# A change to a kernel

A Trainium2 kernel in raw Bass. Each change is traced through the code before it is run; then its result is given, and at the end why.

## The inputs

From the reference program:

~~~python
D_MODEL = 2048
BATCH = 1
SEQ = 256
DEPTH = 1
BLOCK = 128
N_BRANCH = 4
BRANCH_W = D_MODEL // 4
A_HEADS = 4
A_HD = BRANCH_W // (2 * A_HEADS)
B_WIDTH = BRANCH_W
B_BLOCKS = 8
B_CONV = 4
B_C = 8.0
C_HEADS = 4
C_HD = BRANCH_W // C_HEADS
D_HEADS = 8
D_KV = 2
D_GROUP = D_HEADS // D_KV
D_HD = BRANCH_W // D_HEADS
WINDOW = 128
D_FF = -(-8 * D_MODEL // (3 * 256)) * 256
IN_SIZES = (
    2 * A_HEADS * A_HD, 2 * A_HEADS * A_HD, 2 * A_HEADS * A_HD,
    B_WIDTH, B_WIDTH,
    C_HEADS * C_HD, C_HEADS * C_HD, C_HEADS * C_HD, C_HEADS,
    D_HEADS * D_HD, D_KV * D_HD, D_KV * D_HD,
    N_BRANCH * D_MODEL,
)
IN_COLS = sum(IN_SIZES)
RMS_EPS = 1e-6
NEG_INF = -1e30
HEAD_DIM = 128
N_MEM = 256
GRID_W = 64
DIL_PAIRS = ((128, 1), (512, 4), (2048, 16))
A_HEADS_PER_GROUP = 2
A_HEADS_2 = A_HEADS_PER_GROUP * len(DIL_PAIRS)
A_BLOCK = 64
B_Q_HEADS = 6
B_KV_HEADS = 2
B_QBLOCK = 128
ROPE_THETA = 10000.0
N_BRANCH_2 = 3
REL_BUCKETS = 32
REL_MAX_DIST = 1024
def setup_inputs(seed=0):
    out = dict(first_inputs(seed))
    for name, value in second_inputs(seed + 1).items():
        if name != "x":
            out[name + "_2"] = value
    return out
def setup_inputs(seed=0):
    import zlib
    import numpy as np
    out = dict(_drawn_inputs(seed))
    spreads = {}
    factors = {'b_gate': 8.0,
     'diff_lk1': 3.684,
     'diff_lq2': 3.863,
     'diff_subln': 5.655,
     'lru_ba': 8.0,
     'lru_bx': 8.0,
     'swa_sinks': 8.0,
     'norm_ffn': 3.802,
     'g_mix_2': 5.373,
     'g_qa_2': 8.0,
     'g_ka_2': 8.0,
     'g_qb_2': 8.0,
     'g_kb_2': 8.0,
     'g_mem_2': 8.0,
     'g_qc_2': 8.0,
     'g_kc_2': 8.0,
     'g_ffn_2': 8.0}
    for name, (base, spread) in spreads.items():
        noise = np.random.default_rng([zlib.crc32(name.encode()), seed]).standard_normal(out[name].shape)
        drawn = base * np.exp(spread * noise) if base else spread * noise
        out[name] = jnp.asarray(drawn.astype(out[name].dtype))
    for name, factor in factors.items():
        out[name] = (out[name] * factor).astype(out[name].dtype)
    return out
~~~

## The kernel

This version passes the check below. Parts that the changes do not touch are left out, as marked.

~~~python
import math
from contextlib import ExitStack
import numpy as np
import concourse.bass as bass
from concourse import mybir
F32 = mybir.dt.float32
F32R = mybir.dt.float32r
BF16 = mybir.dt.bfloat16
ALU = mybir.AluOpType
ACT = mybir.ActivationFunctionType
AX = mybir.AxisListType.X
P = 128
SEQ = 256
D = 2048
KT = D // P
BW = 512
NB = D // BW
D_FF = 5632
FF_PARTS = (6, 5)
CHUNK_KT = 4
HALF_KT = 2
RAW_SLOTS, PART_SLOTS = 3, 4
AHEAD = 3
# ... lines 24 to 26 left out
KB = 1024
SPANS = ((0, P), (P, 3 * P))
class Block:
    def __init__(self, label, name, b, k0, kn, cols, left, frees=1):
        self.label, self.name, self.b, self.k0, self.kn, self.cols = label, name, b, k0, kn, cols
        self.left, self.frees = left, frees
def stream_plan():
    full = lambda label, name, b, left, **kw: Block(label, name, b, 0, KT, BW, left, **kw)
    plan = [full(f"keep{b}", "w_in", b, "u") for b in range(5)]
# ... lines 36 to 42 left out
    def ffn(mark, gate, up, down, left):
        blocks, block = [], 0
# ... lines 45 to 54 left out
    for n, (y, tiles) in enumerate((("y_cross", 4), ("y_gqa", 6), ("y_dil", 2))):
# ... lines 56 to 63 left out
        self.blocks = stream_plan()
        self.at = {b.label: i for i, b in enumerate(self.blocks)}
        self.chunks, self.halves, self.last_half = [], [], []
# ... lines 67 to 81 left out
class Lanes:
    def __init__(self):
        self.movers, self.tasks, self.made, self.took = [], [], {}, []
    def step(self):
        for lane in (self.movers, self.tasks):
            while lane:
                piece = lane[0]
                if piece[2] > 0:
                    piece[2] -= 1
                    piece[3] += 1
                    break
                try:
                    piece[2] = (next(piece[1]) or 1) - 1
                    piece[3] += 1
                    break
                except StopIteration:
                    lane.remove(piece)
                    self.took.append((piece[0], piece[3]))
    def active(self, name):
        return any(piece[0] == name for lane in (self.movers, self.tasks) for piece in lane)
    def finish(self, name):
        while self.active(name):
            self.step()
    def mover(self, name, part):
        self.movers.append([name, part, 0, 0])
    def task(self, name, part):
        self.tasks.append([name, part, 0, 0])
# ... lines 109 to 113 left out
    def until(self, left, k):
        while self.made.get((left, k), 0) < parts_of(left):
            assert self.movers or self.tasks, (left, k)
            self.step()
# ... lines 118 to 150 left out
ROTATE = Steps("lo_a", "lo_b", "lo", "hi_a", "hi_b", "hi")
HEAD_RUNS = {"kc": [("kc", 0, 0, 4)], "qc": [("qc", 0, 0, 4)], "qb": [("qb", 0, 0, 4)],
             "kb": [("qb", 4, 0, 2), ("kb", 0, 2, 4)], "a0": [("qa", 0, 0, 4)],
# ... lines 154 to 159 stand in the diff
    return 2 if left == "y_dil" else 1
def turn_steps(j, left):
    return 2 if j == NB - 1 and left in ("m", "m2", "v", "v2") else 4
def walk(plan, lanes, stream, evacuate, part):
    def mover(name, *args):
        lanes.mover(name, part(name.split(":")[0], *args))
    def task(name, *args):
        lanes.task(name, part(name.split(":")[0], *args))
# ... lines 168 to 186 left out
    def residual(blocks, kind, left=None, gain=None):
# ... lines 188 to 194 left out
    def ffn(mark, left, gain):
        block = 0
        for half, n in enumerate(FF_PARTS):
            for j in range(n):
                gate, up = plan[f"{mark}gate{block + j}"], plan[f"{mark}up{block + j}"]
                stream(gate)
                if j:
                    lanes.finish(f"hidden_move:{mark}{half}{j - 1}")
                evacuate("ffn_gate", gate, mark, block + j)
                stream(up)
                evacuate("ffn_up", up, gate, mark, block + j)
                mover(f"hidden_move:{mark}{half}{j}", up, f"{mark}hidden{half}", j, block + j)
            last = half == len(FF_PARTS) - 1
# ... lines 208 to 217 stand in the diff
            stream(plan["keep_misc"])
# ... lines 219 to 226 stand in the diff
            task("lru")
        if b == 5:
            task("win")
    task("fox")
    mixing("", 4, ("lru", "diff", "win", "fox"))
    residual([f"out{j}" for j in range(NB)], "out", "v", 1)
    soon("ffn_rows:f1", "f1", at=1)
    task("memory")
# ... lines 235 to 260 left out
class Memory:
    def __init__(self, nc, ctx):
        self.nc = nc
        self.at = (nc.sbuf_base + 31) // 32 * 32
        x, raw = self.region(16 * KB), self.region(RAW_SLOTS * 8 * KB)
        hi, lo = self.region(PART_SLOTS * 4 * KB), self.region(PART_SLOTS * 4 * KB)
        u, r, q = self.region(32 * KB), self.region(48 * KB), self.region(48 * KB)
        spot = self.spot
        self.resid = spot("resid", x, 0, [2, D])
        self.raw = spot("raw", raw, 0, [RAW_SLOTS, CHUNK_KT * BW])
        self.w_hi = spot("w_hi", hi, 0, [PART_SLOTS, HALF_KT * BW], F32R)
        self.w_lo = spot("w_lo", lo, 0, [PART_SLOTS, HALF_KT * BW], F32R)
        self.ident, self.diag_mask = self.small("ident", [P]), self.small("diag_mask", [P])
# ... lines 274 to 284 left out
        self.left = {}
        for name, base, kb, tiles in (("u", u, 0, KT), ("v", u, 0, KT), ("u2", u, 0, KT), ("v2", u, 0, KT),
                                      ("m", r, 0, KT), ("m2", r, 0, KT), ("f1hidden0", r, 0, 24),
                                      ("f1hidden1", r, 0, 24), ("f2hidden0", r, 0, 24), ("f2hidden1", r, 0, 24),
                                      ("mem", q, 8, KT), ("y_lru", q, 24, 4), ("y_diff", q, 32, 4),
                                      ("y_win", q, 40, 4), ("y_fox", r, 40, 4), ("y_cross", q, 36, 4),
                                      ("y_gqa", q, 24, 6), ("y_dil", q, 44, 2)):
# ... lines 292 to 301 left out
        self.keep = (self.lxT, self.lgT, self.aqT, self.akT, self.av, self.dqT, self.cqT, self.ckT, self.cv)
# ... lines 303 to 311 left out
        self.work, self.work2, self.xc = (spot("lru_work", q, 16, [4, SEQ]), spot("lru_work2", q, 20, [4, SEQ]),
                                          spot("xc", q, 24, [4, SEQ]))
        self.gate = [spot(f"gate{i}", q, 4 * i, [2, BW]) for i in range(2)]
        self.mixed = spot("mixed", q, 8, [2, D])
# ... lines 316 to 322 stand in the diff
        self.dest = {"qa": spot("qaT", r, 0, [6, SEQ]), "ka": spot("kaT", r, 6, [6, SEQ]),
                     "qb": spot("qbT", r, 18, [6, SEQ]), "kb": spot("kbT", r, 24, [2, SEQ]),
                     "qc": spot("qcT", r, 28, [4, SEQ]), "kc": spot("kcT", r, 32, [4, SEQ])}
# ... lines 326 to 357 left out
    def spot(self, name, base, kb, shape, dtype=F32):
        return self.nc.alloc_sbuf_tensor_at(name, [P, *shape], dtype, offset=base + int(kb * KB))
# ... lines 360 to 366 left out
    def stage_of(self, heads):
        return self.stage_m if heads == "kc" else self.stage[(HEADS.index(heads) + 1) % 2]
# ... lines 369 to 377 stand in the diff
    "x_squares", "q_scales", "keep_turned",
    "lru_dve", "lru_pe", "lru_act", "lam_landed", "diff_pe", "diff_dve", "diff_act", "diff_squares", "diff_root",
    "win_pe", "win_dve", "win_act", "fox_pe", "fox_dve", "fox_act", "sums_stored", "sums_landed",
    "bias_landed0", "bias_landed1", "gate_tanh", "mixed_added", "ffn_tanh", "ffn_scales", "v_squares", "u2_squares", "v2_squares",
    "mem_landed", "mem_squares", "gain12_done", "q_gain_done",
    "onehots_landed", "bias_rows_summed", "bias_rows_copied", "bias_rows_stored", "bias_spread",
# ... lines 384 to 390 stand in the diff
def columns_of(view, j):
    return view[:, j * BW:(j + 1) * BW]
def sync_program(e, m, s, plan, dram, out):
    def load_chunk(c):
        name, b, k, n, cols = plan.chunks[c]
        if c >= RAW_SLOTS:
            e.wait_ge(s["w_lo_done"], plan.last_half[c - RAW_SLOTS] + 1)
# ... lines 398 to 414 stand in the diff
        e.wait_ge(s["token0_done"], j + 1)
        e.dma_start(columns_of(out[0], j), columns_of(m.resid[:, 0, :], j)).then_inc(s["tokens_stored"], 16)
        e.wait_ge(s[f"acc_freed{b.slot}"], b.after)
        e.dma_start(columns_of(out[1], j), columns_of(m.resid[:, 1, :], j)).then_inc(s["tokens_stored"], 16)
    e.wait_ge(s["tokens_stored"], 16 * 2 * NB)
def pool_program(e, m, s, dram):
    scaled = [0]
    def inverse_root(o, squares, n, done):
        scaled[0] += 1
        e.tensor_scalar(o, squares, 1.0 / n, EPS, ALU.mult, ALU.add).then_inc(s["pool_scaled"], 1)
        e.wait_ge(s["pool_scaled"], scaled[0])
# ... lines 426 to 433 left out
    e.memset(m.ones[:, :], 1.0).then_inc(s["filled"], 1)
    e.memset(m.minus_half[:, :], -0.5).then_inc(s["filled"], 1)
    e.wait_ge(s["filled"], 2)
# ... lines 437 to 442 stand in the diff
                     ("table", m.table[0:32, :]),
                     ("lru_gate_w", m.gate_w[:, :, :])):
        e.dma_start(to, dram[name]).then_inc(s["consts_landed"], 16)
    e.dma_start(m.sink_rows[:, :], dram["sinks"].partition_broadcast(P)).then_inc(s["consts_landed"], 16)
    e.dma_start(m.lam_vec[:, :, :].rearrange("p a b -> p (a b)"), dram["lam_vectors"].partition_broadcast(P)).then_inc(
# ... lines 448 to 453 left out
    e.dma_start(dram["scratch_sums"], m.cfT[0:4, :]).then_inc(s["sums_stored"], 16)
    e.wait_ge(s["sums_stored"], 16)
    e.dma_start(m.sums_all[:, :, :].rearrange("p a b -> p (a b)"),
                dram["scratch_sums"].rearrange("a b -> (a b)").unsqueeze(0).partition_broadcast(P)).then_inc(
        s["sums_landed"], 16)
    row_root(1, m.row_scale["f1"][0])
    for j in range(NB):
        if j:
            e.wait_ge(s["mem_lo"], CHUNK_KT * j)
            e.wait_ge(s["mem_squares"], 2 * j)
        e.dma_start(m.memT[:, :, :], dram["memT"][:, CHUNK_KT * j:CHUNK_KT * (j + 1), :]).then_inc(s["mem_landed"], 16)
        for t in range(2):
            e.dma_start(m.mem_in[:, t, :], columns_of(dram["mem"][t], j)).then_inc(s["mem_landed"], 16)
    row_root(2, m.r_mem)
    def final_row(j):
        e.dma_start(m.final_row[j % 2][:, :],
                    dram["norm_final"][0:1, j * BW:(j + 1) * BW].partition_broadcast(P)).then_inc(
            s[f"final_row_landed{j % 2}"], 16)
    e.wait_ge(s["mem_lo"], KT)
    e.dma_start(m.onehots[0:33, :, :], dram["c_onehots"].rearrange("g p c -> p g c")).then_inc(s["onehots_landed"], 16)
    for g in range(3):
        e.wait_ge(s["bias_rows_copied"], g + 1)
        e.dma_start(dram["scratch_rows"][2 * g:2 * g + 2, :], m.bias_rows[0:2, :]).then_inc(s["bias_rows_stored"], 16)
        e.wait_ge(s["bias_rows_stored"], 16 * (g + 1))
        for h in (2 * g, 2 * g + 1):
            e.dma_start(dram["scratch_bias"][h], dram["scratch_rows"][h:h + 1, :].partition_broadcast(P)).then_inc(
# ... lines 480 to 484 left out
    e.dma_start(m.rope[:, :, :, :], dram["c_rope"]).then_inc(s["rope_landed"], 16)
    e.dma_start(m.head_gain_rows[:, :, :].rearrange("p a b -> p (a b)"),
                dram["head_gain_rows"].partition_broadcast(P)).then_inc(s["rope_landed"], 16)
# ... lines 488 to 496 left out
    for i in range(4):
        hh, qt = divmod(i, 2)
        if i >= 2:
            e.wait_ge(s["dil_pe"], DIL_PE("turn1", i - 2))
        for g in range(3):
            rows = dram["scratch_bias"][2 * g + hh]
# ... lines 503 to 505 left out
def tensor_program(e, m, s, plan):
    lanes = Lanes()
    ready, seen = {}, {}
    bank_free = [None] * 4
    turn = {"task": 0, "moved": 0}
    head_ready = {}
    def need(pair):
        sem, value = pair
        if seen.get(sem, 0) < value:
            seen[sem] = value
            e.wait_ge(s[sem], value)
    def freed(b):
        return (f"acc_freed{b.slot}", b.after)
    def task_bank():
        i = 2 + turn["task"] % 2
        turn["task"] += 1
        if bank_free[i]:
            need(bank_free[i])
        return i, m.bank[i]
    def matmul(o, w, x, start=True, stop=True):
        return e.matmul(o, w, x, start=start, stop=stop, skip_group_check=True)
    def transposes(o, tiles, done):
        need(("ident_landed", 16))
# ... lines 529 to 534 stand in the diff
        v = m.acc[b.slot]
# ... lines 536 to 547 stand in the diff
                for t in range(2):
                    o = v[:, t, 0:b.cols]
                    mm = matmul(o, tile(lhi, t), whi, first, last)
                    mm = matmul(o, tile(lhi, t), wlo, False, last)
                    mm = matmul(o, tile(llo, t), whi, False, last)
            mm.then_inc(s["half_read"], 1)
            lanes.step()
    def evacuate(kind, b, *more):
        pass
    def moved(left, j):
        yield turn_steps(j, left)
        turn["moved"] += 1
        tiles = range(4 * j, 4 * j + 4)
        lanes.wrote(left, tiles)
# ... lines 562 to 578 stand in the diff
        yield 1 + 4 + 3 + 16 + 1
        for n in range(4):
            i, bank = task_bank()
            need(("consts_landed", 16 * 10))
            need(("lru_dve", LRU_DVE("conv33")))
# ... lines 584 to 593 left out
    def paired_scores(o, q, k, done):
        for qt, (a, b) in enumerate(SPANS):
            for n in range(2):
                rows = slice(64 * n, 64 * n + 64)
                mm = matmul(o[n][:, a:b], q[rows, qt * P:(qt + 1) * P], k[rows, 0:b - a], qt == 0)
        mm.then_inc(s[done], 1)
    def banded_scores(o, q, k, done):
        for qt, (a, b) in enumerate(SPANS):
            mm = matmul(o[:, a:b], q[:, qt * P:(qt + 1) * P], k[:, 0:b - a], qt == 0)
        mm.then_inc(s[done], 1)
# ... lines 604 to 607 left out
    def diff():
# ... lines 609 to 636 left out
    def win():
# ... lines 638 to 642 left out
        for j in range(4):
# ... lines 644 to 658 left out
            for kv in range(2):
                rows = slice(64 * kv, 64 * kv + 64)
                mm = banded_av(bank[rows, :], m.dv, m.probT[kv], rows)
# ... lines 662 to 665 left out
    def fox():
# ... lines 667 to 693 left out
    def gate_tanh(b, q):
# ... lines 695 to 729 left out
        yield 12 if name in ("qb", "kb") else 7
        for kind, _, _, _ in HEAD_RUNS[name]:
            head_ready[kind] = ("heads_done", HEADS.index(name) + 1)
    def dense(name, n_heads, group, norms):
# ... lines 734 to 739 left out
        for h in range(n_heads):
# ... lines 741 to 745 left out
            for qt in range(2):
                mm = matmul(bank[:, qt * SEQ:(qt + 1) * SEQ], m.dest[kind][:, h, qt * P:(qt + 1) * P],
                            m.dest[keys][:, kv, :], qt == 0)
            mm.then_inc(s[f"{name}_pe"], 1)
# ... lines 750 to 766 left out
    def dil():
# ... lines 768 to 770 left out
        for n in range(4):
            hh, qt = divmod(n, 2)
            for g in range(3):
# ... lines 774 to 776 left out
                matmul(bank[:, 0:SEQ], m.dest["qa"][:, 2 * g + hh, qt * P:(qt + 1) * P],
                       m.dest["ka"][:, 2 * g + hh, :]).then_inc(s["dil_pe"], 1)
# ... lines 779 to 785 left out
                transposes(bank, [tile(flat, 3 * half + a) for a in range(3)], "dil_pe")
# ... lines 787 to 790 left out
            need(freed(plan["in2_3"]))
            need(freed(plan["in2_4"]))
            for a in range(6):
                g, st = divmod(a, 2)
                mm = matmul(bank[:, 0:P], m.va[:, st, (2 * g + hh) * P:(2 * g + hh + 1) * P],
                            m.probdT[n % 2][:, g, st, :], a == 0, a == 5)
            mm.then_inc(s["dil_pe"], 1)
            yield
# ... lines 799 to 805 stand in the diff
    walk(plan, lanes, stream, evacuate, lambda name, *args: work[name](*args))
    return lanes.took
def scalar_program(e, m, s, plan, dram):
    lanes = Lanes()
    turn = {"moved": 0, "split": 0, "junk": None, "head_squares": 0}
    def activate(o, a, func, **kw):
        return e.activation(o, a, func, **kw)
    def scaled(o, a, scale):
        return e.activation(o, a, ACT.Copy, scale=scale)
    def square_sum(a, o, done, value):
        if turn["junk"]:
            e.wait_ge(s[turn["junk"][0]], turn["junk"][1])
# ... lines 818 to 829 stand in the diff
            e.activation(m.w_hi[:, n % PART_SLOTS, 0:HALF_KT * cols],
                         m.raw[:, c % RAW_SLOTS, o * cols:(o + HALF_KT) * cols], ACT.Copy).then_inc(s["w_hi_done"], 1)
            turn["split"] += 1
    def bias_in(b, q):
        assert not lanes.active("lru")
# ... lines 835 to 853 left out
    def evacuate(kind, b, *more):
        v = m.acc[b.slot]
        freed = s[f"acc_freed{b.slot}"]
        if kind == "keep":
            n = more[0]
            to, scale = m.keep[n], {2: m.r_q64, 5: m.r_q64, 6: m.r_q128}.get(n, m.r_mix)
            e.wait_ge(s["half_read"], b.done)
# ... lines 861 to 869 left out
            scaled(to[:, 1, :], v[:, 1, :], scale[:, 1:2]).then_inc(freed, 1)
        elif kind == "keep_misc":
            e.wait_ge(s["half_read"], b.done)
            e.wait_ge(s["filled"], 4)
# ... lines 874 to 879 left out
        elif kind == "scaled_gate":
            q = more[0]
            e.wait_ge(s["half_read"], b.done)
# ... lines 883 to 892 left out
        elif kind == "ffn_gate":
            mark, i = more
            half_r = m.row_scale[mark][1]
            e.wait_ge(s["half_read"], b.done)
            if i == 0:
                e.wait_ge(s["ffn_scales"], 2 if mark == "f1" else 4)
            e.wait_ge(s["moved_lo"], turn["moved"])
# ... lines 900 to 902 left out
        elif kind == "heads":
            name = more[0]
            row_scale = m.r_mem if name == "mem0" else m.r12
            e.wait_ge(s["half_read"], b.done)
# ... lines 907 to 914 left out
        elif kind == "values":
# ... lines 916 to 919 left out
            e.wait_ge(s["half_read"], b.done)
# ... lines 921 to 924 left out
    def moved(left, j, turned, gain=None):
        yield turn_steps(j, left)
        turn["moved"] += 1
        hi = m.left[left][0]
        e.wait_ge(s["moved_turned"], turn["moved"])
        if gain is None:
            i = activate(hi[:, 4 * j:4 * j + 4, :], turned[:, :, :], ACT.Copy)
        else:
            for k in range(4 * j, 4 * j + 4):
                i = scaled(hi[:, k, :], turned[:, k - 4 * j, :], m.gain(gain, k))
        i.then_inc(s["moved_hi"], 1)
        lanes.wrote(left, range(4 * j, 4 * j + 4))
        yield
# ... lines 938 to 967 stand in the diff
        yield 1 + 4 + 3 + 16 + 1
        for n in range(4):
# ... lines 970 to 980 left out
        activate(m.work[:, :, :], m.decay[:, :, :], ACT.Exp).then_inc(s["lru_act"], 1)
# ... lines 982 to 988 left out
        activate(m.work[:, :, :], m.work[:, :, :], ACT.Sqrt).then_inc(s["lru_act"], 1)
# ... lines 990 to 994 left out
        activate(m.left["y_lru"][0][:, :, :], m.work[:, :, :], ACT.Copy).then_inc(s["lru_act"], 1)
# ... lines 996 to 1005 left out
    def diff():
        for h in range(4):
# ... lines 1008 to 1021 left out
            scaled(m.y_tok[h % 2][:, :, :], bank[:, 0:SEQ].rearrange("p (a b) -> p a b", a=2), 1.0).then_inc(
# ... lines 1023 to 1026 left out
            scaled(m.left["y_diff"][0][:, h, :], bank[:, 0:SEQ], m.diff_cols[:, 0:1]).then_inc(s["diff_act"], 1)
            lanes.wrote("y_diff", [h])
            yield
    def win():
# ... lines 1031 to 1055 left out
    def fox():
# ... lines 1057 to 1077 left out
    def gate_tanh(b, q):
# ... lines 1079 to 1131 left out
    def heads(name, b):
# ... lines 1133 to 1138 left out
        if name == "kc":
            e.wait_ge(s["q_gain_done"], 1)
            e.wait_ge(s["consts_landed"], 16 * 10)
# ... lines 1142 to 1150 left out
    def dense(name, n_heads, group, norms):
# ... lines 1152 to 1154 left out
        for h in range(n_heads):
# ... lines 1156 to 1171 left out
            e.wait_ge(s[f"{name}_pe"], DENSE_PE("turn", h))
            scaled(pT[:, :, :], bank[:, :].rearrange("p (a b) -> p a b", a=2), 1.0).then_inc(s[f"{name}_act"], 1)
# ... lines 1174 to 1177 left out
            activate(m.left[f"y_{name}"][0][:, h, :], bank[:, 0:SEQ], ACT.Copy).then_inc(s[f"{name}_act"], 1)
            lanes.wrote(f"y_{name}", [h])
            yield
    def dil():
# ... lines 1182 to 1184 left out
        for n in range(4):
# ... lines 1186 to 1193 left out
            e.wait_ge(s["dil_dve"], DIL_DVE("max", n))
            activate(flat, flat, ACT.Exp, bias=stat[:, 0:1], accum_out=stat[:, 2:3]).then_inc(s["dil_act"], 1)
            yield 3
            for half in range(2):
                bank = task_bank()
                e.wait_ge(s["dil_pe"], DIL_PE(f"turn{half}", n))
                scaled(turned[:, 384 * half:384 * (half + 1)], bank[:, 0:384], 1.0).then_inc(s["dil_act"], 1)
            yield
            bank = task_bank()
            yield
            e.wait_ge(s["dil_pe"], DIL_PE("av", n))
# ... lines 1205 to 1217 stand in the diff
    walk(plan, lanes, stream, evacuate, lambda name, *args: work[name](*args))
    return lanes.took
def vector_program(e, m, s, plan):
    lanes = Lanes()
    turn = {"split": 0, "moved": 0, "bank": 0, "total": 0}
    def tt(o, a, b, op):
        return e.tensor_tensor(o, a, b, op)
    def ts(o, a, s1, op0, s2=None, op1=None):
        return e.tensor_scalar(o, a, s1, None, op0) if op1 is None else e.tensor_scalar(o, a, s1, s2, op0, op1)
# ... lines 1227 to 1235 stand in the diff
                s["w_lo_done"], 1)
            turn["split"] += 1
    def stream(b):
        for j in range(b.n):
            split_ahead(b.first + j)
            for i in range(HALF_KT):
                lanes.until(b.left, HALF_KT * j + i)
            lanes.step()
    def evacuate(kind, b, *more):
        v = m.acc[b.slot]
        freed = s[f"acc_freed{b.slot}"]
        if kind == "biased_gate":
# ... lines 1248 to 1250 left out
            e.wait_ge(s["half_read"], b.done)
            stt(gate[:, 1, :], v[:, 1, :], m.r_mix[:, 1:2], gate[:, 0, :], ALU.mult, ALU.add)
            stt(gate[:, 0, :], v[:, 0, :], m.r_mix[:, 0:1], gate[:, 0, :], ALU.mult, ALU.add).then_inc(freed, 1)
        elif kind == "branch":
# ... lines 1255 to 1260 left out
            else:
                e.wait_ge(s["gate_tanh"], q + 1)
            e.wait_ge(s["half_read"], b.done)
# ... lines 1264 to 1269 left out
            if n:
                e.wait_ge(freed, b.after)
                if n > 1:
                    e.wait_ge(s["mixed_added"], (12 if mark else 0) + NB * (n - 2) + c + 1)
# ... lines 1274 to 1282 stand in the diff
                    i = tt(x, v[:, t, :], x, ALU.add)
                if kind == "out_tokens" and t == 0:
                    i.then_inc(s["token0_done"], 1)
            i.then_inc(freed, 1)
        elif kind == "ffn_gate":
# ... lines 1288 to 1292 left out
        elif kind == "ffn_up":
# ... lines 1294 to 1298 left out
            e.wait_ge(s["half_read"], b.done)
            stt(sig[:, 0, :], sig[:, 0, :], half_r2[:, 0:1], v[:, 0, :], ALU.mult, ALU.mult)
            stt(sig[:, 1, :], sig[:, 1, :], half_r2[:, 1:2], v[:, 1, :], ALU.mult, ALU.mult).then_inc(freed, 1)
    def turn_squares(tokens, turned, steps, done):
        squares = tokens.rearrange("p t (m n b) -> p t m n b", m=4, n=4)
        to = turned[:, :, :].rearrange("p m (t i b) -> p t m i b", t=2, i=4)
        for n in range(16):
            i, f = divmod(n, 4)
            mm = e.transpose(to[32 * f:32 * f + 32, :, :, i, :], squares[32 * i:32 * i + 32, :, :, f, :])
            if n == 15:
                mm.then_inc(s[done], 1)
            if (n + 1) % (16 // steps) == 0:
                yield
    def moved(left, j, tokens, turned, gain=None):
        yield from turn_squares(tokens, turned, turn_steps(j, left), "moved_turned")
        turn["moved"] += 1
        hi, lo = m.left[left]
        e.wait_ge(s["moved_hi"], turn["moved"])
        if gain is None:
            tiles = slice(4 * j, 4 * j + 4)
# ... lines 1319 to 1329 left out
    def row_total(squares, done, value):
        e.wait_ge(s[done], value)
        tt_total = e.tensor_reduce(m.totals[turn["total"]], squares.rearrange("p (t j) -> p t j", j=NB), AX, ALU.add)
        tt_total.then_inc(s["row_total"], 1)
        turn["total"] += 1
    def take_low(left, source, gain, k, hi_done, lo_done):
        hi, lo = m.left[left]
        e.wait_ge(s[hi_done], k + 1)
# ... lines 1338 to 1354 stand in the diff
        e.wait_ge(s["lam_landed"], 16)
        for i in range(2):
            tt(m.lam_vec[:, 2 * i, :], m.lam_vec[:, 2 * i, :], m.lam_vec[:, 2 * i + 1, :], ALU.mult).then_inc(done, 1)
            e.wait_ge(done, at(f"prod{i}"))
            e.tensor_reduce(lam[:, i:i + 1], m.lam_vec[:, 2 * i, :], AX, ALU.add).then_inc(done, 1)
        yield
        e.wait_ge(s["diff_act"], DIFF_ACT("lam"))
        tt(lam[:, 2:3], lam[:, 1:2], lam[:, 0:1], ALU.subtract).then_inc(done, 1)
        e.wait_ge(done, at("lam_diff"))
        ts(m.lam_col, lam[:, 2:3], -LAM_INIT, ALU.add).then_inc(done, 1)
        e.wait_ge(s["consts_landed"], 16 * 10)
# ... lines 1366 to 1371 stand in the diff
        steps = [n]
        def after(i):
# ... lines 1374 to 1396 left out
    def lru():
        done, at = s["lru_dve"], LRU_DVE
        e.wait_ge(s["consts_landed"], 16 * 10)
# ... lines 1400 to 1403 left out
        tt(m.soft_e, m.lru_cols[:, 7, :], m.neg, ALU.min).then_inc(done, 1)
# ... lines 1405 to 1409 left out
        tt(m.soft, m.soft, m.neg, ALU.add).then_inc(done, 1)
# ... lines 1411 to 1435 left out
        stt(m.work[:, :, :], m.work[:, :, :], 1.0, m.work2[:, :, :], ALU.add, ALU.mult).then_inc(done, 1)
        yield 3
        e.wait_ge(s["lru_act"], LRU_ACT("tanh"))
        ts(m.decay[:, :, :], m.work[:, :, :], 1.0, ALU.add).then_inc(done, 1)
        yield 2
        e.wait_ge(done, at("decay"))
        tt(m.work[:, :, :], m.decay[:, :, :], m.decay[:, :, :], ALU.mult).then_inc(done, 1)
        yield 2
        e.wait_ge(done, at("decay2"))
        stt(m.work[:, :, :], m.work[:, :, :], 1.0, m.work2[:, :, :], ALU.add, ALU.mult).then_inc(done, 1)
        yield 2
        e.wait_ge(done, at("loss"))
        ts(m.work[:, :, :], m.work[:, :, :], -1.0, ALU.mult, 2.0 ** -100, ALU.max).then_inc(done, 1)
# ... lines 1449 to 1478 left out
        hi, lo = m.left["y_lru"]
# ... lines 1480 to 1486 left out
    def diff():
        done, at = s["diff_dve"], DIFF_DVE
        gain = m.diff_cols
        for h in range(4):
# ... lines 1491 to 1529 left out
            hi, lo = m.left["y_diff"]
# ... lines 1531 to 1535 left out
    def win():
        done, at = s["win_dve"], WIN_DVE
# ... lines 1538 to 1542 left out
        for j in range(4):
# ... lines 1544 to 1571 left out
            hi, lo = m.left["y_win"]
# ... lines 1573 to 1576 left out
    def fox():
        done, at = s["fox_dve"], FOX_DVE
        rows = slice(0, 36)
# ... lines 1580 to 1608 left out
        for h in range(4):
# ... lines 1610 to 1627 left out
            hi, lo = m.left["y_fox"]
# ... lines 1629 to 1632 left out
    def gate_tanh(b, q):
# ... lines 1634 to 1647 left out
        left, first = ("v", 0) if mark == "f1" else ("v2", 2)
# ... lines 1649 to 1693 left out
    def heads(name, b):
# ... lines 1695 to 1706 left out
        def rotate(t):
# ... lines 1708 to 1712 left out
            x0, x1, work = pairs[:, :, :, 0], pairs[:, :, :, 1], m.rope_work[:, :, :]
# ... lines 1714 to 1720 left out
            e.wait_ge(done, at("lo", k))
            tt(work, x1, cos, ALU.mult).then_inc(done, 1)
            e.wait_ge(done, at("hi_b", k))
            tt(outs[:, :, :, 1], outs[:, :, :, 1], work, ALU.add).then_inc(done, 1)
# ... lines 1725 to 1728 left out
        if rotary:
# ... lines 1730 to 1735 left out
            e.wait_ge(s["rotate"], ROTATE("hi", n - 3))
# ... lines 1737 to 1743 left out
    def dense(name, n_heads, group, norms):
# ... lines 1745 to 1747 left out
        done = s[f"{name}_dve"]
        for h in range(n_heads):
# ... lines 1750 to 1762 left out
            hi, lo = m.left[f"y_{name}"]
            e.wait_ge(s[f"{name}_act"], DENSE_ACT("y_hi", h))
            tt(lo[:, h, :], bank[:, 0:SEQ], hi[:, h, :].bitcast(F32), ALU.subtract).then_inc(done, 1)
            lanes.wrote(f"y_{name}", [h])
            yield
    def dil():
# ... lines 1769 to 1771 left out
        done, at = s["dil_dve"], DIL_DVE
        for n in range(4):
# ... lines 1774 to 1777 left out
            for g in range(3):
                bank = task_bank()
                e.wait_ge(s["dil_pe"], DIL_PE(f"scores{g}", n))
                tt(p[:, g, :], bank[:, 0:SEQ], p[:, g, :], ALU.add).then_inc(done, 1)
# ... lines 1782 to 1785 left out
            e.wait_ge(s["dil_act"], DIL_ACT("exp", n))
# ... lines 1787 to 1795 left out
            hi, lo = m.left["y_dil"]
            o = slice(qt * P, (qt + 1) * P)
            e.wait_ge(s["dil_act"], DIL_ACT("y_hi", n))
# ... lines 1799 to 1805 stand in the diff
    walk(plan, lanes, stream, evacuate, lambda name, *args: work[name](*args))
    return lanes.took
def build(nc, dram, out):
    plan = Stream()
# ... lines 1810 to 1830 left out
def blocks(w, width=BW):
# ... lines 1832 to 1834 left out
def column(v):
    return np.ascontiguousarray(v.reshape(-1, P).T)
def constants():
    pos = np.arange(P, dtype=np.float32)
    diff = pos[:, None] - pos[None, :]
# ... lines 1840 to 1868 left out
def lay_out(i):
# ... lines 1870 to 1879 left out
    for k, n in enumerate(order):
        wb = i["w_branch"][0, n]
        a[f"w_branch{k}"] = blocks(wb[pair] if n == 3 else wb)
    a["w_out"] = blocks(i["w_out"][0])
    a["w_ffn_gate"], a["w_ffn_up"] = blocks(i["w_ffn_gate"][0]), blocks(i["w_ffn_up"][0])
    a["w_ffn_down"] = blocks(i["w_ffn_down"][0])
    a["x"] = i["x"].reshape(2, P, D)
# ... lines 1887 to 1892 stand in the diff
    a["lru_cols"] = np.stack([column(i["lru_conv_w"][0, j]) for j in range(4)] +
                             [column(i[n][0]) for n in ("lru_conv_b", "lru_ba", "lru_bx", "lru_lambda")], 1)
    diag = np.zeros((2, 4, P, P), np.float32)
    for g, n in enumerate(("lru_wa", "lru_wx")):
# ... lines 1897 to 1922 left out
def kernel(**inputs):
# ... lines 1924 to 1927 left out
    dram = {n: nc.dram_tensor(f"in_{n}", v.shape, mybir.dt.from_np(v.dtype), kind="ExternalInput").ap()
            for n, v in arrays.items()}
    dram["scratch_bias"] = nc.dram_tensor("scratch_bias", (6, P, BW), F32, kind="Internal").ap()
    dram["scratch_rows"] = nc.dram_tensor("scratch_rows", (6, BW), F32, kind="Internal").ap()
    dram["scratch_sums"] = nc.dram_tensor("scratch_sums", (4, SEQ), F32, kind="Internal").ap()
# ... lines 1933 to 1936 left out
~~~

## The check

Each version is built for the chip and then run in the instruction-level simulator with its race detector on. The run must end, and the outputs must be finite and agree with the reference within bounds. A version can fail by a data race, a semaphore race, a deadlock, NaN or inf, wrong values, a read of memory that it has not written, or a refusal by the build. The simulator fills memory that was never written with NaN and refuses most reads of bytes that still belong to an earlier tile.

## Change 1, to the kernel above

~~~diff
--- before.py
+++ after.py
@@ -154,6 +154,7 @@
              "a1": [("qa", 4, 0, 2), ("ka", 0, 2, 4)], "a2": [("ka", 2, 0, 4)]}
 HEADS = tuple(HEAD_RUNS)
 KEEP_TURNED = (0, 1, 2, 3, 5, 6, 7)
+X_TILES = ((0,), (1,), *((k, k + 1) for k in range(2, KT, 2)))
 BLOCK_HEADS = {"mem0": "kc", "in2_0": "qc", "in2_1": "qb", "in2_2": "kb", "in2_5": "a0", "in2_6": "a1",
                "in2_7": "a2"}
 def parts_of(left):
@@ -208,10 +209,9 @@
             downs = [f"{mark}down{half}{j}" for j in range(NB)]
             residual(downs, "out_tokens" if last and mark == "f2" else "down", left if last else None, gain)
             block += n
-    for j in range(NB):
-        mover(f"x_move:{j}", j)
+    for n, tiles in enumerate(X_TILES):
+        mover(f"x_move:{n}", tiles)
     task("rows")
-    task("lam")
     lanes.step()
     for b in range(9):
         if b == 5:
@@ -219,8 +219,12 @@
             evacuate("keep_misc", plan["keep_misc"])
             task("diff")
         stream(plan[f"keep{b}"])
-        lanes.finish("rows")
-        evacuate("keep", plan[f"keep{b}"], b)
+        if b == 0:
+            task("first_out", plan["keep0"])
+            task("lam")
+        else:
+            lanes.finish("first_out")
+            evacuate("keep", plan[f"keep{b}"], b)
         if b in KEEP_TURNED:
             mover(f"keep_turn:{b}", plan[f"keep{b}"], b)
         if b == 0:
@@ -316,7 +320,9 @@
         self.silu = [spot(f"silu{i}", q, 4 * i, [2, BW]) for i in range(2)]
         self.spare = [spot(f"spare{i}", q, 4 * i, [4, SEQ]) for i in range(2)]
         self.mixed_turned = spot("mixed_turned", q, 24, [4, SEQ])
-        self.xT, self.memT = spot("xT", r, 0, [KT, SEQ]), spot("memT", q, 40, [CHUNK_KT, SEQ])
+        x_all = spot("xT", r, 0, [KT + KT * SEQ])
+        self.x_first, self.xT = x_all[:, 0:KT + 2 * SEQ], x_all[:, KT:].rearrange("p (k s) -> p k s", k=KT)
+        self.memT = spot("memT", q, 40, [CHUNK_KT, SEQ])
         self.mem_in = spot("mem_in", q, 44, [2, BW])
         self.onehots, self.bias_rows = spot("onehots", q, 40, [3, BW]), spot("bias_rows", q, 46, [BW])
         self.final_row = [spot(f"final_row{i}", q, 40 + 2 * i, [BW]) for i in range(2)]
@@ -369,9 +375,12 @@
     def turned_of(self, heads):
         return self.heads_turned[0 if heads == "kc" else 1]
     def gain(self, which, k):
+        if which == "mix":
+            return self.x_first[:, k:k + 1]
         return self.gain12[:, k:k + 1] if which == "12" else self.gains[:, which, k:k + 1]
 SEMAPHORES = (
-    "ident_landed", "gains_landed", "first_landed", *(f"xT_landed{j}" for j in range(NB)), "consts_landed", "filled", "act_warm",
+    "ident_landed", "gains_landed", "first_landed0", "first_landed1", "first_hi", "first_lo", "x_first_landed",
+    *(f"xT_landed{j}" for j in range(NB)), "consts_landed", "filled", "act_warm",
     *(f"x_landed{t}{j}" for t in range(2) for j in range(NB)), *(f"raw_landed{i}" for i in range(RAW_SLOTS)),
     "w_hi_done", "w_lo_done", "half_read", "acc_freed0", "acc_freed1",
     "u_hi", "u_lo", "mem_hi", "mem_lo", "heads_squared", "heads_done", "moved_turned", "moved_hi", "moved_lo", "row_total", "row_root", "pool_scaled",
@@ -384,7 +393,7 @@
     "final_row_landed0", "final_row_landed1", "normed", "norm_squares", "rope_landed",
     "head_squares", "head_root", "head_scaled", "rotate",
     "cross_pe", "cross_dve", "cross_act", "gqa_pe", "gqa_dve", "gqa_act",
-    "skew_landed0", "skew_landed1", "dil_pe", "dil_dve", "dil_act", "token0_done", "tokens_stored",
+    "skew_landed0", "skew_landed1", "dil_pe", "dil_dve", "dil_act", "token0_done", "token0_read", "tokens_stored",
 )
 def tile(view, j):
     return view[:, j * P:(j + 1) * P]
@@ -398,17 +407,17 @@
         e.dma_start(m.raw[:, c % RAW_SLOTS, 0:n * cols], dram[name][b, :, k * cols:(k + n) * cols]).then_inc(
             s[f"raw_landed{c % RAW_SLOTS}"], 16)
     half = HALF_KT * BW
-    e.dma_start(m.raw[:, 0, 0:half], dram["w_in"][0, :, 0:half]).then_inc(s["first_landed"], 16)
+    for i in range(HALF_KT):
+        e.dma_start(columns_of(m.raw[:, 0, :], i), columns_of(dram["w_in"][0], i)).then_inc(s[f"first_landed{i}"], 16)
     e.dma_start(m.raw[:, 0, half:2 * half], dram["w_in"][0, :, half:2 * half]).then_inc(s["raw_landed0"], 16)
     for j in range(1, NB):
         tiles = slice(CHUNK_KT * j, CHUNK_KT * (j + 1))
         e.dma_start(m.xT[:, tiles, :], dram["xT"][:, tiles, :]).then_inc(s[f"xT_landed{j}"], 16)
-        if j < RAW_SLOTS:
-            load_chunk(j)
+        load_chunk(j)
     for j in range(NB):
         for t in range(2):
             e.dma_start(columns_of(m.resid[:, t, :], j), columns_of(dram["x"][t], j)).then_inc(s[f"x_landed{t}{j}"], 16)
-    for c in range(RAW_SLOTS, len(plan.chunks)):
+    for c in range(NB, len(plan.chunks)):
         load_chunk(c)
     for j in range(NB):
         b = plan[f"f2down1{j}"]
@@ -437,6 +446,8 @@
     e.memset(m.table[32:33, :], 1.0).then_inc(s["filled"], 1)
     e.wait_ge(s["filled"], 3)
     e.memset(m.cf_tok[:, :, :], 0.0).then_inc(s["filled"], 1)
+    e.wait_ge(s[f"x_landed1{NB - 1}"], 16)
+    e.dma_start(m.ident[:, :], dram["c_ident"]).then_inc(s["ident_landed"], 16)
     for name, to in (("c_diag_mask", m.diag_mask[:, :]), ("c_dist_a", m.dist_a[:, :]), ("c_dist_d", m.dist_d[:, :]),
                      ("lru_cols", m.lru_cols[:, :, :]), ("subln_col", m.subln_col[:, :]),
                      ("head_gain_cols", m.head_gain_cols[:, :]), ("fox_bias", m.fox_bias[0:36, :]),
@@ -529,6 +540,19 @@
         for i, a in enumerate(tiles):
             t = e.transpose(o[:, i * P:(i + 1) * P], a, m.ident[:, :])
         t.then_inc(s[done], 1)
+    def last_half(b, v, hi, lo):
+        left_hi, left_lo = m.left[b.left]
+        for t in range(2):
+            for i in range(HALF_KT):
+                kt = b.kn - HALF_KT + i
+                need(ready[b.left, kt])
+                whi, wlo = hi[:, i * b.cols:(i + 1) * b.cols], lo[:, i * b.cols:(i + 1) * b.cols]
+                o, last = v[:, t, 0:b.cols], i == HALF_KT - 1
+                matmul(o, tile(left_hi[:, kt, :], t), whi, False, last)
+                matmul(o, tile(left_hi[:, kt, :], t), wlo, False, last)
+                mm = matmul(o, tile(left_lo[:, kt, :], t), whi, False, last)
+            mm.then_inc(s["half_read" if t else "token0_read"], 1)
+        lanes.step()
     def stream(b):
         if b.before:
             need((f"acc_freed{b.slot}", b.before))
@@ -536,12 +560,18 @@
         left_hi, left_lo = m.left[b.left]
         for j in range(b.n):
             h = b.first + j
-            e.wait_ge(s["w_lo_done"], h + 1)
+            if h:
+                e.wait_ge(s["w_lo_done"], h + 1)
             hi, lo = m.w_hi[:, h % PART_SLOTS, :], m.w_lo[:, h % PART_SLOTS, :]
+            if h == len(plan.halves) - 1:
+                last_half(b, v, hi, lo)
+                continue
             for i in range(HALF_KT):
                 kt = HALF_KT * j + i
                 first, last = kt == 0, kt == b.kn - 1
                 lanes.until(b.left, kt)
+                if h == 0:
+                    need(("w_lo_done" if i else "first_lo", 1))
                 need(ready[b.left, kt])
                 whi, wlo = hi[:, i * b.cols:(i + 1) * b.cols], lo[:, i * b.cols:(i + 1) * b.cols]
                 lhi, llo = left_hi[:, kt, :], left_lo[:, kt, :]
@@ -562,17 +592,19 @@
         for k in tiles:
             ready[left, k] = ("moved_lo", turn["moved"])
         yield
-    def x_move(j):
-        for k in range(CHUNK_KT * j, CHUNK_KT * (j + 1)):
+    def x_move(tiles):
+        for k in tiles:
             ready["u", k] = ("u_lo", k + 1)
             lanes.wrote("u", [k])
         yield
     def rows():
-        yield 7
+        yield 10
+    def first_out(b):
+        yield
     def lam():
         yield 2
     def keep_turn(block, b):
-        yield 8
+        yield 8 if b else 9
     def turned(b):
         return ("keep_turned", KEEP_TURNED.index(b) + 1)
     def lru():
@@ -799,7 +831,7 @@
             bank_free[i] = ready["y_dil", hh] = ("dil_dve", DIL_DVE("y_lo", n))
             lanes.wrote("y_dil", [hh])
             yield
-    work = {"x_move": x_move, "rows": rows, "lam": lam, "keep_turn": keep_turn, "lru": lru, "diff": diff, "win": win, "fox": fox, "gate_tanh": gate_tanh,
+    work = {"x_move": x_move, "rows": rows, "first_out": first_out, "lam": lam, "keep_turn": keep_turn, "lru": lru, "diff": diff, "win": win, "fox": fox, "gate_tanh": gate_tanh,
             "mixed_move": mixed_move, "row_squares": row_squares, "resid_move": resid_move, "ffn_rows": ffn_rows,
             "hidden_move": hidden_move, "memory": memory, "final_rows": final_rows, "table": table, "norm": norm,
             "heads": heads, "dense": dense, "dil": dil}
@@ -818,12 +850,18 @@
         e.activation(m.junk[:, 0:a.shape[1]], a, ACT.Square, accum_out=o).then_inc(s[done], 1)
         turn["junk"] = (done, value)
     def split_ahead(h):
-        while turn["split"] < min(h + min(AHEAD, h + 1) + 1, len(plan.halves)):
+        while turn["split"] < min(h + min(AHEAD, h // 2) + 1, len(plan.halves)):
             n = turn["split"]
             c, o, cols = plan.halves[n]
             if n == 0:
-                e.wait_ge(s["first_landed"], 16)
-            elif o == 0 or n == 1:
+                for i in range(HALF_KT):
+                    lanes.until("u", i)
+                    e.wait_ge(s[f"first_landed{i}"], 16)
+                    e.activation(columns_of(m.w_hi[:, 0, :], i), columns_of(m.raw[:, 0, :], i), ACT.Copy).then_inc(
+                        s["w_hi_done" if i else "first_hi"], 1)
+                turn["split"] = 1
+                continue
+            if o == 0 or n == 1:
                 e.wait_ge(s[f"raw_landed{c % RAW_SLOTS}"], 16 * (c // RAW_SLOTS + 1))
             if n >= PART_SLOTS:
                 e.wait_ge(s["half_read"], n - PART_SLOTS + 1)
@@ -938,30 +976,37 @@
     def task_bank():
         turn["bank"] = turn.get("bank", -1) + 1
         return m.bank[2 + turn["bank"] % 2]
-    def x_move(j):
-        if j == 0:
+    def x_move(tiles):
+        if tiles[0] == 0:
+            e.wait_ge(s["x_first_landed"], 16)
+        elif tiles[0] == 2:
+            e.wait_ge(s["xT_landed0"], 16)
             e.wait_ge(s["gains_landed"], 16)
-        e.wait_ge(s[f"xT_landed{j}"], 16)
-        for k in range(CHUNK_KT * j, CHUNK_KT * (j + 1)):
-            scaled(m.left["u"][0][:, k, :], m.xT[:, k, :], m.gain(0, k)).then_inc(s["u_hi"], 1)
+        elif tiles[0] % CHUNK_KT == 0:
+            e.wait_ge(s[f"xT_landed{tiles[0] // CHUNK_KT}"], 16)
+        for k in tiles:
+            scaled(m.left["u"][0][:, k, :], m.xT[:, k, :], m.gain("mix", k)).then_inc(s["u_hi"], 1)
             lanes.wrote("u", [k])
         yield
     def rows():
-        yield
+        yield 5
         for j in range(NB):
-            yield
             for t in range(2):
                 e.wait_ge(s[f"x_landed{t}{j}"], 16)
                 square_sum(columns_of(m.resid[:, t, :], j), m.squares_x[:, NB * t + j:NB * t + j + 1],
                            "x_squares", 2 * j + t + 1)
-        yield 2
+            yield
+        yield
+    def first_out(b):
+        evacuate("keep", b, 0)
+        yield
     def lam():
         yield
         e.wait_ge(s["diff_dve"], DIFF_DVE("sum1"))
         activate(m.attn[3][:, 0:2], m.attn[3][:, 0:2], ACT.Exp).then_inc(s["diff_act"], 1)
         yield
     def keep_turn(block, b):
-        yield 8
+        yield 8 if b else 9
     def lru():
         e.wait_ge(s["lru_dve"], LRU_DVE("e"))
         activate(m.soft_e, m.soft_e, ACT.Exp).then_inc(s["lru_act"], 1)
@@ -1205,13 +1250,13 @@
             activate(m.left["y_dil"][0][:, hh, qt * P:(qt + 1) * P], bank[:, 0:P], ACT.Copy).then_inc(s["dil_act"], 1)
             lanes.wrote("y_dil", [hh])
             yield
+    e.dma_start(m.x_first, dram["x_first"]).then_inc(s["x_first_landed"], 16)
+    e.dma_start(m.xT[:, 2:CHUNK_KT, :], dram["xT"][:, 2:CHUNK_KT, :]).then_inc(s["xT_landed0"], 16)
     e.dma_start(m.gains[:, :, :], dram["gains"]).then_inc(s["gains_landed"], 16)
-    e.dma_start(m.xT[:, 0:CHUNK_KT, :], dram["xT"][:, 0:CHUNK_KT, :]).then_inc(s["xT_landed0"], 16)
-    e.dma_start(m.ident[:, :], dram["c_ident"]).then_inc(s["ident_landed"], 16)
     e.wait_ge(s["filled"], 2)
     scaled(m.junk[:, 0:16], m.minus_half[:, :], 1.0).then_inc(s["act_warm"], 1)
     turn["junk"] = ("act_warm", 1)
-    work = {"x_move": x_move, "rows": rows, "lam": lam, "keep_turn": keep_turn, "lru": lru, "diff": diff, "win": win, "fox": fox, "gate_tanh": gate_tanh,
+    work = {"x_move": x_move, "rows": rows, "first_out": first_out, "lam": lam, "keep_turn": keep_turn, "lru": lru, "diff": diff, "win": win, "fox": fox, "gate_tanh": gate_tanh,
             "mixed_move": mixed_move, "row_squares": row_squares, "resid_move": resid_move, "ffn_rows": ffn_rows,
             "hidden_move": hidden_move, "memory": memory, "final_rows": final_rows, "table": table, "norm": norm,
             "heads": heads, "dense": dense, "dil": dil}
@@ -1227,9 +1272,18 @@
     def stt(o, a, c, b, op0, op1):
         return e.scalar_tensor_tensor(o, a, c, b, op0, op1)
     def split_ahead(h):
-        while turn["split"] < min(h + min(AHEAD, h + 1) + 1, len(plan.halves)):
+        while turn["split"] < min(h + min(AHEAD, h // 2) + 1, len(plan.halves)):
             n = turn["split"]
             c, o, cols = plan.halves[n]
+            if n == 0:
+                for i in range(HALF_KT):
+                    lanes.until("u", i)
+                    e.wait_ge(s["w_hi_done" if i else "first_hi"], 1)
+                    tt(columns_of(m.w_lo[:, 0, :], i), columns_of(m.raw[:, 0, :], i),
+                       columns_of(m.w_hi[:, 0, :], i).bitcast(F32), ALU.subtract).then_inc(
+                        s["w_lo_done" if i else "first_lo"], 1)
+                turn["split"] = 1
+                continue
             hi, lo = m.w_hi[:, n % PART_SLOTS, 0:HALF_KT * cols], m.w_lo[:, n % PART_SLOTS, 0:HALF_KT * cols]
             e.wait_ge(s["w_hi_done"], n + 1)
             tt(lo, m.raw[:, c % RAW_SLOTS, o * cols:(o + HALF_KT) * cols], hi.bitcast(F32), ALU.subtract).then_inc(
@@ -1274,9 +1328,14 @@
                 tt(m.mixed[:, :, cs], m.mixed[:, :, cs], gate[:, :, :], ALU.add).then_inc(s["mixed_added"], 1)
         elif kind in ("out", "down", "out_tokens"):
             j = more[0]
-            e.wait_ge(s["half_read"], b.done)
+            if b is plan.blocks[-1]:
+                e.wait_ge(s["token0_read"], 1)
+            else:
+                e.wait_ge(s["half_read"], b.done)
             for t in range(2):
                 x = columns_of(m.resid[:, t, :], j)
+                if t and b is plan.blocks[-1]:
+                    e.wait_ge(s["half_read"], b.done)
                 if kind == "out":
                     i = stt(x, v[:, t, :], 0.5, x, ALU.mult, ALU.add)
                 else:
@@ -1338,17 +1397,19 @@
         stt(lo[:, k, :], source, m.gain(gain, k), hi[:, k, :].bitcast(F32), ALU.mult, ALU.subtract).then_inc(
             s[lo_done], 1)
         lanes.wrote(left, [k])
-    def x_move(j):
-        for k in range(CHUNK_KT * j, CHUNK_KT * (j + 1)):
-            take_low("u", m.xT[:, k, :], 0, k, "u_hi", "u_lo")
+    def x_move(tiles):
+        for k in tiles:
+            take_low("u", m.xT[:, k, :], "mix", k, "u_hi", "u_lo")
         yield
     def rows():
-        yield 6
+        yield 9
         row_total(m.squares_x, "x_squares", 8)
         yield
         e.wait_ge(s["row_root"], 1)
         ts(m.r_q64, m.r_mix, 64 ** -0.5, ALU.mult)
         ts(m.r_q128, m.r_mix, 128 ** -0.5, ALU.mult).then_inc(s["q_scales"], 1)
+    def first_out(b):
+        yield
     def lam():
         done, at = s["diff_dve"], DIFF_DVE
         lam, gain = m.attn[3], m.diff_cols
@@ -1366,6 +1427,8 @@
         ts(gain[:, 0:1], m.subln_col[:, :], 1.0 - LAM_INIT, ALU.mult).then_inc(done, 1)
         yield
     def keep_turn(block, b):
+        if b == 0:
+            yield
         e.wait_ge(s[f"acc_freed{block.slot}"], block.after)
         yield from turn_squares(m.keep_tok[KEEP_TURNED.index(b) % 2][:, :, :], m.keep[b], 8, "keep_turned")
     def log1p(o, a, v, v2, done, n):
@@ -1799,7 +1862,7 @@
             tt(lo[:, hh, o], bank[:, 0:P], hi[:, hh, o].bitcast(F32), ALU.subtract).then_inc(done, 1)
             lanes.wrote("y_dil", [hh])
             yield
-    work = {"x_move": x_move, "rows": rows, "lam": lam, "keep_turn": keep_turn, "lru": lru, "diff": diff, "win": win, "fox": fox, "gate_tanh": gate_tanh,
+    work = {"x_move": x_move, "rows": rows, "first_out": first_out, "lam": lam, "keep_turn": keep_turn, "lru": lru, "diff": diff, "win": win, "fox": fox, "gate_tanh": gate_tanh,
             "mixed_move": mixed_move, "row_squares": row_squares, "resid_move": resid_move, "ffn_rows": ffn_rows,
             "hidden_move": hidden_move, "memory": memory, "final_rows": final_rows, "table": table, "norm": norm,
             "heads": heads, "dense": dense, "dil": dil}
@@ -1887,6 +1950,7 @@
     a["mem"] = i["mem_2"].reshape(2, P, D)
     for to, of in (("xT", i["x"]), ("memT", i["mem_2"])):
         a[to] = of.reshape(SEQ, KT, P).transpose(2, 1, 0)
+    a["x_first"] = np.concatenate([column(i["norm_mix"].reshape(-1)), a["xT"][:, 0:2, :].reshape(P, 2 * SEQ)], 1)
     a["gains"] = np.stack([column(i[n].reshape(-1)) for n in
                            ("norm_mix", "norm_ffn", "norm_final", "g_mix_2", "g_ffn_2", "g_mem_2")], 1)
     a["norm_final"] = i["norm_final"].reshape(1, D)
~~~

### Trace

1. Diff, in order.
- `X_TILES`: (0,), (1,), then seven pairs; `x_move` now takes tiles.
- walk: block 0's evacuation becomes task `first_out`; `lam` is queued after it.
- Memory: `x_all`, 16 + 16·256 = 4112 floats at r+0; `x_first` is floats 0..527, `xT` starts at float 16.
- `gain("mix")` reads `x_first`.
- Semaphores: `first_landed0/1`, `first_hi`, `first_lo`, `x_first_landed`, `token0_read`.
- sync: two first-half loads; chunk 3 is loaded before the x loads.
- Pool: `ident` DMA after `x_landed13`.
- PE: `last_half`, the first half in two parts, yield counts.
- ACT and DVE: split look-ahead `h // 2`, half 0 in two parts, new waits, lane counts.
- DVE: the last block reads token 0 on `token0_read`.
- Host: `x_first` array.

2. Layout of `x_first`. The host concatenates `column(norm_mix)` [128,16] with `xT[:, 0:2, :]` as [128,512], 528 columns. The DMA fills floats 0..527, so tiles 0 and 1 land at 16..527, where `xT[:, 0:2]` looks. ACT loads `xT[:, 2:4]`; sync loads 4..15. Every tile has one writer before its read.

3. Does the extra 64 bytes collide? `x_all` ends at r+16448 instead of r+16384. Whatever lies at r+16 KB is in left-out lines. One class is covered: a keep result waits `half_read` for keep0's end, which PE reaches only after `u_lo` 16, so every `xT` read is over. An early writer there is not shown.

4. Waits in ACT `x_move`. Tiles (0,) wait `x_first_landed`; (1,) needs none, being the same DMA on the same queue. (2,3) wait `xT_landed0` and `gains_landed`; 4, 8, 12 wait `xT_landed1..3`; 6, 10, 14 share the preceding wait. DVE reads after `u_hi` k+1, which follows these. The scale is a [128,1] SBUF pointer, legal on both engines.

5. Half 0. ACT waits `first_landed0`, copies 512 columns, increments `first_hi`; the second part increments `w_hi_done` to 1. DVE waits `first_hi`, subtracts, increments `first_lo`; then `w_hi_done` 1 gives `w_lo_done` 1. PE tile 0 needs `first_lo`, tile 1 needs `w_lo_done` 1, and half 1 waits 2. Counts remain one per half. The Trainium skill gives ACT and DVE strict FIFO queues, so the later increment stands behind the first part's work on that engine.

6. Look-ahead. h=0 splits half 0; h=1 half 1; h=2 halves 2,3; h=3 half 4; h=4 halves 5,6; h=6 reaches half 9. Half 6 needs `half_read` 3, that is halves 0..2, whose u tiles are 0..5. ACT has run six steps by then, through tiles 8,9. From h=6 the depth is 3, within four slots. No circular need appears.

7. Could sync stall on chunk 3? Its slot is 0 and it waits `w_lo_done` ≥ `last_half[0]`+1 = 2. xT 1..3 and chunks 1, 2 are issued before it. Half 1 needs only `raw_landed0`, issued earlier. ACT's first x wait is step 6, after half 1. The wait is met; chunk 3 then raises `raw_landed0` from 16 to 32, after ACT's wait for 16 was consumed.

8. Lane counts. Step 1 is the explicit one; step 2 falls inside `until("u", 1)`, on PE in its own loop; then eight more end keep0 at step 10. Tiles: 0, 1, (2,3) … (14,15) at step 9, always ahead of their half. `rows` takes PE 10, ACT 5+4+1=10, DVE 9+1=10. `first_out` takes 1 each, `lam` 2 each, `keep_turn:0` 9 each (DVE 1+8). All agree.

9. Order around `first_out`. DVE totals at step 10, needing `x_squares` 8, issued by ACT in steps 6..9. ACT evacuates keep0 at step 11, during keep1. PE is then in the other accumulator, provided slots alternate. DVE step 11 only yields in `keep_turn:0`, then waits `row_root`; step 12 waits `acc_freed`, already issued by ACT. Without the added DVE yield this wait would come in step 11, ahead of the q scales. The printed lines show no cycle. keep1's evacuation is preceded by `finish("first_out")`, so freed counts keep their order.

10. Later `lam` and `lru`. `lam` occupies steps 12, 13: DVE products first, ACT `Exp` second, DVE difference after it. The old count put `lam` at 8, 9, `lru` at 10 and the end of `keep_turn:0` at 17; now `lru` starts at 14 and the turn ends at 19. The turn therefore ends earlier in `lru`'s own steps. The assertion that `lru` is inactive in `bias_in` sits beyond left-out callers; a delay of three steps is the exposure, since `lru` starts four steps later and the stream one.

11. `ident` on Pool. The wait for `x_landed13` depends on sync's x loads, shown reachable in step 7. PE transposes still need `ident_landed` 16, and no second DMA adds to it. The ten const loads keep their count.

12. `last_half`. The last block's last two tiles run token 0 for both tiles, then token 1. The hidden tiles' `ready` entries were already required by earlier down blocks using the same left. All products accumulate with start False. `token0_read` follows token 0's last matmul, and the Trainium skill says matmuls complete in program order. `half_read` is still raised once, after token 1.

13. Does DVE reading token 0 meet PE writing token 1 in one bank? `v[:, t, 0:512]` is 512 fp32, 2 KiB per token. The Trainium skill makes that a whole bank, and a matmul may not cross one, so the two tokens use different banks. DVE waits `half_read` before t=1, and `freed` follows it.

14. Weighing. The riskiest new access is the token 0 read during token 1's matmuls, closed by `token0_read` and the bank split. The early partial weights are closed by `first_lo`. The 64 bytes at r+16 KB and the `lru` assertion remain unseen. No printed line leads to a failure, so a pass is forecast.

Verdict before the run: it passes the check (chance of passing: 81 in 100).

### Result

The version passed the check.

## Why change 1 passed

A near version read memory that it had not written, or went out of bounds:

~~~text
RuntimeError: Attempt to read data for sbuf tensor xT_148 (id: 105) accessed memory that's potentially conflicting with
  - x_first_147 (line 364, 
~~~

From that version to this one:

~~~diff
--- before.py
+++ after.py
@@ -321,6 +321,7 @@
         self.spare = [spot(f"spare{i}", q, 4 * i, [4, SEQ]) for i in range(2)]
         self.mixed_turned = spot("mixed_turned", q, 24, [4, SEQ])
-        self.x_first = spot("x_first", r, 0, [KT + 2 * SEQ])
-        self.xT, self.memT = spot("xT", r, 4 * KT / KB, [KT, SEQ]), spot("memT", q, 40, [CHUNK_KT, SEQ])
+        x_all = spot("xT", r, 0, [KT + KT * SEQ])
+        self.x_first, self.xT = x_all[:, 0:KT + 2 * SEQ], x_all[:, KT:].rearrange("p (k s) -> p k s", k=KT)
+        self.memT = spot("memT", q, 40, [CHUNK_KT, SEQ])
         self.mem_in = spot("mem_in", q, 44, [2, BW])
         self.onehots, self.bias_rows = spot("onehots", q, 40, [3, BW]), spot("bias_rows", q, 46, [BW])
@@ -1250,5 +1251,5 @@
             lanes.wrote("y_dil", [hh])
             yield
-    e.dma_start(m.x_first[:, :], dram["x_first"]).then_inc(s["x_first_landed"], 16)
+    e.dma_start(m.x_first, dram["x_first"]).then_inc(s["x_first_landed"], 16)
     e.dma_start(m.xT[:, 2:CHUNK_KT, :], dram["xT"][:, 2:CHUNK_KT, :]).then_inc(s["xT_landed0"], 16)
     e.dma_start(m.gains[:, :, :], dram["gains"]).then_inc(s["gains_landed"], 16)
~~~

The easiest place to break was the memory shared by `x_first` and `xT`. One DMA, `e.dma_start(m.x_first, dram["x_first"])`, brings floats 0..527 per partition: 16 gains, then x tiles 0 and 1 as 512 floats. Those two tiles are afterwards read as `m.xT[:, k, :]`.

The near version made two tensors: `x_first` at r+0, 528 floats (2112 bytes), and `xT` at r+`4 * KT / KB` KB, which is r+64 bytes. The addresses were already right, since tile 0 starts at float 16 in both. The bytes of tiles 0 and 1 had been written under `x_first` and were read under `xT`. The message names that pair: a read of `xT_148` meets memory potentially conflicting with `x_first_147`.

The passing version allocates once, `x_all = spot("xT", r, 0, [KT + KT * SEQ])`, and makes both names views of it: `x_all[:, 0:KT + 2 * SEQ]` and `x_all[:, KT:].rearrange(...)`. Writer and reader now belong to one tensor, while each address stays the same. The DMA operand loses `[:, :]` because `m.x_first` is already a view.

The deciding rule is the checker's ownership of bytes, taken from the check's statement and the message, not from a skill page. What a chip would do with the near version is not run.

The trace in hindsight. The forecast was right. Step 2 decided the near version's place: it put tiles 0 and 1 at floats 16..527, with the DMA filling 0..527, and both recount correctly. It matched addresses only and never asked under which tensor the bytes are owned, although `x_all` answers that, so the real risk was closed in part. 

Steps 3, 9 and 10 rested on left-out lines: what lies at r+16 KB, whether the accumulator slots alternate, and who calls `bias_in`. Step 13 also depends on the unprinted placement of the accumulators. The pass settles, for the simulator, that none of these fails there; it settles nothing about a chip.

To carry over. When a change loads part of a buffer through a new name and reads it through an old one, check that both are views of one allocation; for most reads, equal byte addresses in two tensors do not satisfy this checker.
